# Attention phase: merged side-work generator for late modulation and weight sums, deferred bias scaling, output stores moved to another DMA queue

A Trainium2 kernel in Tile, reviewed for correctness before it was run.

## The reference

~~~python
import math
import jax, jax.numpy as jnp
from jax import lax
import numpy as np
D_MODEL = 1024
BATCH = 1
SEQ = 1024
DEPTH = 1
CHUNK = 64
HEAD_DIM = 64
N_HEADS_FOX = 8
N_HEADS_CHUNK = 8
WIDTH_FOX = N_HEADS_FOX * HEAD_DIM
WIDTH_CHUNK = N_HEADS_CHUNK * HEAD_DIM
LEFT_CHUNKS = 8
BAND_CHUNKS = LEFT_CHUNKS + 1
REL_CLIP = 128
Q_BLOCK = 128
D_FF = 2816
CONV_WIDTH = 3
LN_EPS = 1e-5
N_MOD = 6
PROJ_SIZES = (WIDTH_FOX, WIDTH_FOX, WIDTH_FOX, N_HEADS_FOX,
              WIDTH_CHUNK, WIDTH_CHUNK, WIDTH_CHUNK, D_MODEL, D_MODEL)
PROJ_COLS = sum(PROJ_SIZES)
kernel_name = "fox_chunkattn_gated_hybrid_deepnorm_adaln"
def _layer_norm(x, gain=None, bias=None):
    xf = x.astype(jnp.float32)
    mu = jnp.mean(xf, axis=-1, keepdims=True)
    var = jnp.mean(jnp.square(xf - mu), axis=-1, keepdims=True)
    y = (xf - mu) * lax.rsqrt(var + LN_EPS)
    if gain is not None:
        y = y * gain.astype(jnp.float32) + bias.astype(jnp.float32)
    return y.astype(x.dtype)
def _forgetting_attention(q, k, v, f_logit):
    b, s, h, dh = q.shape
    n_blk = s // Q_BLOCK
    log_f = jax.nn.log_sigmoid(f_logit.astype(jnp.float32))
    cum = jnp.cumsum(log_f, axis=1).transpose(0, 2, 1)
    scale = 1.0 / math.sqrt(dh)
    k_pos = jnp.arange(s)
    q_blocks = q.reshape(b, n_blk, Q_BLOCK, h, dh).transpose(1, 0, 2, 3, 4)
    cum_blocks = cum.reshape(b, h, n_blk, Q_BLOCK).transpose(2, 0, 1, 3)
    neg = jnp.finfo(jnp.float32).min
    def block(args):
        qb, cq, i = args
        q_pos = i * Q_BLOCK + jnp.arange(Q_BLOCK)
        logits = jnp.einsum('bqhd,bkhd->bhqk', qb, k).astype(jnp.float32) * scale
        logits = logits + cq[:, :, :, None] - cum[:, :, None, :]
        mask = k_pos[None, :] <= q_pos[:, None]
        logits = jnp.where(mask[None, None], logits, neg)
        p = jax.nn.softmax(logits, axis=-1).astype(v.dtype)
        return jnp.einsum('bhqk,bkhd->bqhd', p, v)
    out = lax.map(block, (q_blocks, cum_blocks, jnp.arange(n_blk)))
    return out.transpose(1, 0, 2, 3, 4).reshape(b, s, h * dh)
def _chunk_band_attention(q, k, v, rel_table):
    b, s, h, dh = q.shape
    n_c = s // CHUNK
    band = BAND_CHUNKS * CHUNK
    qc = q.reshape(b, n_c, CHUNK, h, dh)
    pad = ((0, 0), (LEFT_CHUNKS, 0), (0, 0), (0, 0), (0, 0))
    kp = jnp.pad(k.reshape(b, n_c, CHUNK, h, dh), pad)
    vp = jnp.pad(v.reshape(b, n_c, CHUNK, h, dh), pad)
    band_idx = jnp.arange(n_c)[:, None] + jnp.arange(BAND_CHUNKS)[None, :]
    kb = kp[:, band_idx].reshape(b, n_c, band, h, dh)
    vb = vp[:, band_idx].reshape(b, n_c, band, h, dh)
    valid = jnp.repeat(band_idx >= LEFT_CHUNKS, CHUNK, axis=1)
    q_off = LEFT_CHUNKS * CHUNK + np.arange(CHUNK)
    rel = np.clip(q_off[:, None] - np.arange(band)[None, :], -REL_CLIP, REL_CLIP) + REL_CLIP
    bias = rel_table[:, rel].astype(jnp.float32)
    scale = 1.0 / math.sqrt(dh)
    logits = jnp.einsum('bcqhd,bckhd->bchqk', qc, kb).astype(jnp.float32) * scale
    logits = logits + bias[None, None]
    logits = jnp.where(valid[None, :, None, None, :], logits, jnp.finfo(jnp.float32).min)
    p = jax.nn.softmax(logits, axis=-1).astype(v.dtype)
    out = jnp.einsum('bchqk,bckhd->bcqhd', p, vb)
    return out.reshape(b, s, h * dh)
def _causal_depthwise_conv(u, w, bias):
    s = u.shape[1]
    up = jnp.pad(u, ((0, 0), (CONV_WIDTH - 1, 0), (0, 0)))
    y = bias
    for j in range(CONV_WIDTH):
        y = y + w[j] * up[:, j:j + s]
    return y
def setup_inputs(seed: int = 0) -> dict:
    key = jax.random.key(seed)
    ks = jax.random.split(key, 20)
    beta = (8.0 * DEPTH) ** -0.25
    f32 = jnp.float32
    nrm = lambda k, shape: jax.random.normal(k, shape, f32)
    col_scale = np.concatenate([
        np.ones(2 * WIDTH_FOX), beta * np.ones(WIDTH_FOX), 0.5 * np.ones(N_HEADS_FOX),
        np.ones(2 * WIDTH_CHUNK), beta * np.ones(WIDTH_CHUNK), np.ones(2 * D_MODEL)]).astype(np.float32)
    w_in = nrm(ks[2], (DEPTH, D_MODEL, PROJ_COLS)) * (D_MODEL ** -0.5) * jnp.asarray(col_scale)
    b_f = jnp.linspace(1.0, 5.0, N_HEADS_FOX, dtype=f32)[None, :] + 0.1 * nrm(ks[3], (DEPTH, N_HEADS_FOX))
    rel_bias = 0.5 * nrm(ks[4], (DEPTH, N_HEADS_CHUNK, 2 * REL_CLIP + 1))
    w_br_fox = nrm(ks[5], (DEPTH, WIDTH_FOX, D_MODEL)) * WIDTH_FOX ** -0.5
    w_br_chunk = nrm(ks[6], (DEPTH, WIDTH_CHUNK, D_MODEL)) * WIDTH_CHUNK ** -0.5
    w_out = nrm(ks[7], (DEPTH, D_MODEL, D_MODEL)) * (D_MODEL ** -0.5) * beta
    w_up = nrm(ks[8], (DEPTH, D_MODEL, 2 * D_FF)) * D_MODEL ** -0.5
    conv_w = 0.3 * nrm(ks[9], (DEPTH, CONV_WIDTH, 2 * D_FF)) + jnp.array([0.0, 0.0, 1.0], f32)[None, :, None]
    conv_b = 0.01 * nrm(ks[10], (DEPTH, 2 * D_FF))
    w_down = nrm(ks[11], (DEPTH, D_FF, D_MODEL)) * (D_FF ** -0.5) * beta
    w_ada = 0.2 * nrm(ks[12], (DEPTH, D_MODEL, N_MOD * D_MODEL)) * D_MODEL ** -0.5
    b_ada = 0.01 * nrm(ks[13], (DEPTH, N_MOD * D_MODEL))
    ln1_g = 1.0 + 0.05 * nrm(ks[14], (DEPTH, D_MODEL))
    ln1_b = 0.01 * nrm(ks[15], (DEPTH, D_MODEL))
    ln2_g = 1.0 + 0.05 * nrm(ks[16], (DEPTH, D_MODEL))
    ln2_b = 0.01 * nrm(ks[17], (DEPTH, D_MODEL))
    x = nrm(ks[0], (BATCH, SEQ, D_MODEL))
    c = nrm(ks[1], (BATCH, D_MODEL))
    return {"x": x, "c": c, "w_in": w_in, "b_f": b_f, "rel_bias": rel_bias,
            "w_br_fox": w_br_fox, "w_br_chunk": w_br_chunk, "w_out": w_out,
            "w_up": w_up, "conv_w": conv_w, "conv_b": conv_b, "w_down": w_down,
            "w_ada": w_ada, "b_ada": b_ada, "ln1_g": ln1_g, "ln1_b": ln1_b,
            "ln2_g": ln2_g, "ln2_b": ln2_b}
def reference(x, c, w_in, b_f, rel_bias, w_br_fox, w_br_chunk, w_out, w_up, conv_w,
              conv_b, w_down, w_ada, b_ada, ln1_g, ln1_b, ln2_g, ln2_b):
    alpha = (2.0 * DEPTH) ** 0.25
    b, s, _ = x.shape
    split_points = list(np.cumsum(PROJ_SIZES)[:-1])
    cond = jax.nn.silu(c)
    for l in range(DEPTH):
        mod = cond @ w_ada[l] + b_ada[l]
        sh1, sc1, g1, sh2, sc2, g2 = jnp.split(mod[:, None, :], N_MOD, axis=-1)
        h = _layer_norm(x) * (1.0 + sc1) + sh1
        proj = h @ w_in[l]
        q_a, k_a, v_a, f_a, q_c, k_c, v_c, gate_a, gate_c = jnp.split(proj, split_points, axis=-1)
        heads_a = lambda t: t.reshape(b, s, N_HEADS_FOX, HEAD_DIM)
        heads_c = lambda t: t.reshape(b, s, N_HEADS_CHUNK, HEAD_DIM)
        o_a = _forgetting_attention(heads_a(q_a), heads_a(k_a), heads_a(v_a), f_a + b_f[l])
        o_c = _chunk_band_attention(heads_c(q_c), heads_c(k_c), heads_c(v_c), rel_bias[l])
        merged = (jax.nn.sigmoid(gate_a) * (o_a @ w_br_fox[l])
                  + jax.nn.sigmoid(gate_c) * (o_c @ w_br_chunk[l]))
        mix = merged @ w_out[l]
        x = _layer_norm(alpha * x + (1.0 + g1) * mix, ln1_g[l], ln1_b[l])
        h = _layer_norm(x) * (1.0 + sc2) + sh2
        u = _causal_depthwise_conv(h @ w_up[l], conv_w[l], conv_b[l])
        a, val = jnp.split(u, 2, axis=-1)
        y = (jax.nn.silu(a) * val) @ w_down[l]
        x = _layer_norm(alpha * x + (1.0 + g2) * y, ln2_g[l], ln2_b[l])
    return x
_drawn_inputs = setup_inputs
def setup_inputs(seed=0):
    import zlib
    import numpy as np
    out = dict(_drawn_inputs(seed))
    spreads = {}
    factors = {'rel_bias': 6.987, 'conv_b': 8.0, 'b_ada': 6.538, 'ln1_b': 5.338, 'ln2_b': 5.76}
    for name, (base, spread) in spreads.items():
        noise = np.random.default_rng([zlib.crc32(name.encode()), seed]).standard_normal(out[name].shape)
        drawn = base * np.exp(spread * noise) if base else spread * noise
        out[name] = __import__('jax').numpy.asarray(drawn.astype(out[name].dtype))
    for name, factor in factors.items():
        out[name] = (out[name] * factor).astype(out[name].dtype)
    return out
~~~

## The kernel before

This version passed the check below.

Parts that the change does not touch are left out, as marked.

~~~python
import math
from functools import partial
from itertools import chain, count, cycle
from contextlib import ExitStack
import numpy as np
import concourse.bass as bass
import concourse.tile as tile
from concourse import mybir
from concourse._compat import with_exitstack
F32 = mybir.dt.float32
F32R = mybir.dt.float32r
AF = mybir.ActivationFunctionType
ALU = mybir.AluOpType
PSUM = bass.MemoryType.PSUM
DRAM = bass.MemoryType.DRAM
P = 128
S = 1024
D = 1024
NT = S // P
KD = D // P
H = 512
DFF = 2816
NFF = DFF // P
NHEAD = 8
DH = 64
ALPHA = 2.0 ** 0.25
EPS = 1e-5
SCALE = 1.0 / math.sqrt(DH)
NEG = -1e30
BIG = 3e38
HEAD = 8
EARLY = 3
NPAIR = NFF // 2
FIRST = 4
LAST = 6
ROWS = 4
@with_exitstack
def body(ctx, tc, a, out):
# ... lines 39 to 44 left out
    def opened(**kw):
        cm = tc.tile_pool(reuse_waits="tile", **kw)
        return cm, cm.__enter__()
    const = ctx.enter_context(tc.tile_pool(name="const", bufs=1))
    small = ctx.enter_context(tc.tile_pool(name="small", bufs=4))
    dram = ctx.enter_context(tc.tile_pool(name="dram", bufs=1, space=DRAM))
    wp = ctx.enter_context(tc.tile_pool(name="wp", bufs=2))
    edge = ctx.enter_context(tc.tile_pool(name="edge", bufs=1, side="right"))
    po.memset(edge.tile([P, 56], F32, name="edge", tag="edge"), 0.0)
    def ctile(name, shape, src=None, dt=F32):
        t = const.tile(shape, dt, name=name, tag=name)
# ... lines 56 to 70 left out
    od = dram.tile([2, 8, P, H], F32, name="od", tag="od")
    gd = dram.tile([2, 16, P, H], F32, name="gd", tag="gd")
    xd = dram.tile([NT, P, D], F32, name="xd", tag="xd")
    hx = dram.tile([KD, P, H], F32, name="hx", tag="hx")
    md = dram.tile([HEAD, 2, P, H], F32, name="md", tag="md")
    yd = dram.tile([NPAIR, 2, P, S], F32, name="yd", tag="yd")
    sd = dram.tile([NPAIR, 3, P, H], F32, name="sd", tag="sd")
    td = dram.tile([NPAIR, 4, P, H], F32, name="td", tag="td")
    wd = dram.tile([HEAD, 4, P, H], F32, name="wd", tag="wd")
    fd = dram.tile([NHEAD * NT, P], F32, name="fd", tag="fd")
    rd = dram.tile([2 * NHEAD, S], F32, name="rd", tag="rd")
    def load_w(src, shape):
        st = wp.tile(shape, F32, name=nm("ws"), tag="ws")
        sy.dma_start(out=st, in_=src)
        return st
    def split(st, shape, pool=None):
        n = 2 if pool is None else 1
        hi = (pool or wp).tile(shape, F32R, name=nm("wh"), tag="wh", bufs=n)
        lo = (pool or wp).tile(shape, F32R, name=nm("wl"), tag="wl", bufs=n)
# ... lines 90 to 94 left out
    def split_scaled(pool, tag, src, row, dst, eng=None):
        st = pool.tile([P, D], F32, name=nm("ws"), tag=tag, bufs=2 if tag == "ws" else 1)
# ... lines 97 to 101 left out
    def norm_scale(src, n=2, st=None):
        if st is None:
            st = small.tile([P, n, 6], F32, name=nm("st"), tag=f"st{n}", bufs=4 if n == 2 else 1)
            for i in range(n):
                ve.bn_stats(out=st[:, i, :], in_=src[:, i * D // n : (i + 1) * D // n])
        mv = small.tile([P, 2], F32, name=nm("mv"), tag="mv")
        ve.bn_aggr(out=mv, in_=st.rearrange("p a b -> p (a b)"))
        v = small.tile([P, 1], F32, name=nm("v"), tag="v")
        ve.tensor_scalar_add(v, mv[:, 1:2], EPS)
        sd = small.tile([P, 1], F32, name=nm("sd"), tag="sd")
        se.activation(out=sd, in_=mv[:, 1:2], func=AF.Sqrt, bias=epst[:, 0:1])
        y = small.tile([P, 1], F32, name=nm("y"), tag="y")
        ve.reciprocal(out=y, in_=sd)
        t = small.tile([P, 1], F32, name=nm("t"), tag="t")
        ve.scalar_tensor_tensor(out=t, in0=y, scalar=v, in1=y, op0=ALU.mult, op1=ALU.mult)
        ve.tensor_scalar(out=t, in0=t, scalar1=-0.5, scalar2=1.5, op0=ALU.mult, op1=ALU.add)
        r = small.tile([P, 1], F32, name=nm("r"), tag="r")
        ve.tensor_tensor(out=r, in0=y, in1=t, op=ALU.mult)
        return mv, r
    def normalise(dst, src, on_act=False, st=None):
        mv, r = norm_scale(src, 2, st)
        if on_act:
            b = small.tile([P, 1], F32, name=nm("nb"), tag="nb")
            ve.scalar_tensor_tensor(out=b, in0=mv[:, 0:1], scalar=-1.0, in1=r, op0=ALU.mult, op1=ALU.mult)
            se.activation(out=dst, in_=src, func=AF.Identity, scale=r, bias=b)
        else:
            ve.tensor_scalar(out=dst, in0=src, scalar1=mv[:, 0:1], scalar2=r, op0=ALU.subtract, op1=ALU.mult)
    def ada_src(v, c0, n):
        return a["w_ada"][:, v * D + c0 : v * D + c0 + n].rearrange("(k p) n -> p k n", p=P)
    def ada_acc(acc, k, w):
        if k == 0:
            ve.tensor_scalar_mul(acc, w, cond[:, 0:1])
        else:
            ve.scalar_tensor_tensor(out=acc, in0=w, scalar=cond[:, k : k + 1], in1=acc, op0=ALU.mult, op1=ALU.add)
    def ada_bias(ps, v, c0, n, plus_one):
        sl = slice(v * KD + c0 // P, v * KD + (c0 + n) // P)
        ps = ps[:, 0 : n // P]
        if plus_one:
            ve.scalar_tensor_tensor(out=modc[:, sl], in0=ps, scalar=1.0, in1=bada[:, sl], op0=ALU.add, op1=ALU.add)
        else:
            ve.tensor_tensor(out=modc[:, sl], in0=ps, in1=bada[:, sl], op=ALU.add)
    def ada_sums(ps, acc, n):
        for j in range(n // P):
            pe.matmul(ps[:, j : j + 1], acc[:, j * P : (j + 1) * P], ones[:, 0:1], start=True, stop=True)
    def ada_fold(ps, acc, v, c0, n, plus_one):
        ada_sums(ps, acc, n)
        ada_bias(ps, v, c0, n, plus_one)
# ... lines 149 to 156 left out
    def spread_row(pool, psp, v, row, scale=1.0):
        for half in range(2):
            ps = psp.tile([P, H], F32, name=nm("psrow"), tag="mm")
            for j in range(4):
                c = pool.tile([P, P], F32, name=nm("gc"), tag="gc", bufs=2)
# ... lines 162 to 166 left out
    def transposed(psp, tag, tmpp, tiles, js, dst, sc, sh, lo_engs, hb=2):
        for i, j in enumerate(js):
            ps = psp.tile([P, H], F32, name=nm("pst"), tag=tag)
            for t in range(4):
                pe.transpose(ps[:, t * P : (t + 1) * P], tiles[t][:, j * P : (j + 1) * P], ident)
            h32 = tmpp.tile([P, H], F32, name=nm("h32"), tag="h32", bufs=hb)
# ... lines 173 to 177 left out
    def mm3(ps, wh, wl, xh, xl, start, stop):
        pe.matmul(ps, wh, xh, start=start, stop=False)
        pe.matmul(ps, wh, xl, start=False, stop=False)
        pe.matmul(ps, wl, xh, start=False, stop=stop)
    def halves(half):
        return slice(half * H, (half + 1) * H)
    order = [c for p in zip(range(HEAD), range(HEAD, 2 * HEAD)) for c in p] + list(range(2 * HEAD, NFF))
    h1_cm, h1p = opened(name="h1", bufs=1)
    h1h = [h1p.tile([P, S], F32R, name=f"h1h{k}", tag=f"h1h{k}") for k in range(KD)]
    h1l = [h1p.tile([P, S], F32R, name=f"h1l{k}", tag=f"h1l{k}") for k in range(KD)]
    es = ExitStack()
    pmm = es.enter_context(tc.tile_pool(name="pmm", bufs=3, space=PSUM, reuse_waits="tile"))
    pss = es.enter_context(tc.tile_pool(name="pss", bufs=2, space=PSUM, reuse_waits="tile"))
    pst = es.enter_context(tc.tile_pool(name="pst", bufs=2, space=PSUM, reuse_waits="tile"))
    pso = es.enter_context(tc.tile_pool(name="pso", bufs=1, space=PSUM, reuse_waits="tile"))
# ... lines 193 to 195 left out
    class Stream:
        def __init__(self, units):
# ... lines 198 to 201 left out
            self.gen = None
        def load(self):
            if self.pl < len(self.parts) and self.pl - self.ps < 2:
                _, (src, shape) = self.parts[self.pl]
# ... lines 206 to 217 left out
        def prime(self, u):
            while len(self.ready.get(u, [])) < len(self.units[u].parts):
                if not self.loaded:
                    self.load()
                assert self.split()
        def step(self):
            unit = self.units[self.cur]
            if self.gen is None:
                self.prime(self.cur)
                self.gen = unit.run(self.ready.pop(self.cur, []))
            cost = next(self.gen, None)
            if cost is None:
                self.live -= len(unit.parts)
                self.gen = None
                self.cur += 1
                cost = 0.0
                self.load()
            else:
                self.load()
                self.split()
            return cost
        def finish(self, upto):
            while self.cur < upto:
                self.step()
    class Unit:
        def __init__(self, parts, run, cost):
            self.parts, self.run, self.cost = parts, run, cost
    zf = const.tile([P, NT, NHEAD], F32, name="zf", tag="zf")
    v_now = {}
    qk = {}
    stores = []
    def begun():
        while stores:
            stores.pop(0)()
    def unit_v(br, grp):
        n = 264 if (br, grp) == (1, 0) else 256
        def run(ws):
            tiles = [ap0.tile([P, 2, NT, P], F32R, name=nm("vs"), tag="vs", bufs=3) for _ in range(2)]
            v_now[br, grp] = tiles
            for t in range(NT):
                ps = pmm.tile([P, H], F32, name=nm("psv"), tag="mm")
                for k in range(KD):
                    wh, wl = ws[k // 4]
                    xh, xl = h1h[k][:, t * P : (t + 1) * P], h1l[k][:, t * P : (t + 1) * P]
                    r = (wh[:, k % 4, :], wl[:, k % 4, :])
# ... lines 263 to 265 left out
                for i in range(2):
                    src = ps[:, i * P : (i + 1) * P].rearrange("p (h d) -> p h d", h=2)
                    se.copy(out=tiles[i][:, :, t, 0:DH], in_=src)
                    ve.tensor_sub(out=tiles[i][:, :, t, DH:P], in0=src, in1=tiles[i][:, :, t, 0:DH])
                if n == 264:
                    ve.tensor_tensor(out=zf[:, t, :], in0=ps[:, 256:264], in1=bfr[:, t, :], op=ALU.add)
                yield 2.6
        parts = [(a[f"w_v{br}{grp}"][kk], [P, 4, n]) for kk in range(2)]
        return Unit(parts, run, 20.8)
    def run_f(_):
        n = NT * NHEAD
        z = zf.rearrange("p t h -> p (t h)")
        na = fp.tile([P, n], F32, name="na", tag="na", bufs=1)
        mn = fp.tile([P, n], F32, name="mn", tag="mn", bufs=1)
# ... lines 280 to 285 left out
        ps = pst.tile([P, H], F32, name="psf", tag="t")
        pe.matmul(ps[:, 0:n], tri, mn, start=True, stop=True)
        ps2 = pst.tile([P, H], F32, name="psf2", tag="t")
        pe.matmul(ps2[:, 0:n], ones, mn, start=True, stop=True)
        off = fp.tile([P, NT, NHEAD], F32, name="off", tag="off", bufs=1)
# ... lines 291 to 294 left out
        cum = fp.tile([P, NHEAD, NT], F32, name="cum", tag="cum", bufs=1)
        ve.tensor_tensor(out=cum.rearrange("p h t -> p t h"), in0=ps[:, 0:n].rearrange("p (t h) -> p t h", t=NT),
                         in1=off, op=ALU.add)
        ps3 = pst.tile([P, H], F32, name="psf3", tag="t")
        pe.transpose(ps3[0:n, 0:P], cum.rearrange("p h t -> p (h t)"), ident)
        fr = fp.tile([n, P], F32, name="fr", tag="fr", bufs=1)
        se.mul(out=fr, in_=ps3[0:n, 0:P], mul=-1.0 / SCALE)
        sy.dma_start(out=fd, in_=fr)
        yield 1.0
    def qk_tiles(ip, which):
        dst = [ap0.tile([P, S], F32R, name=nm("qm"), tag=("qs", "m1")[which], bufs=4) for _ in range(2)]
        qk.setdefault(ip, []).append(dst)
        return dst
    def qk_half(dst, w, half):
        sl = halves(half)
        ps = pmm.tile([P, H], F32, name=nm("psq"), tag="mm")
        for k in range(KD):
# ... lines 312 to 314 left out
        for i in range(2):
            own, other = slice(i * DH, (i + 1) * DH), slice((1 - i) * DH, (2 - i) * DH)
            se.copy(out=dst[i][own, sl], in_=ps[own, :])
            ve.tensor_sub(out=dst[i][other, sl], in0=ps[own, :], in1=dst[i][own, sl])
        yield 2.6
    def unit_qk(ip, *which):
        def run(ws):
            dst = [qk_tiles(ip, w) for w in which]
            for half in range(2):
                for i in range(len(which)):
                    yield from qk_half(dst[i], ws[i], half)
        return Unit([(a["w_qk"][2 * ip + w], [P, KD, P]) for w in which], run, 10.4 * len(which))
    gates = iter([2 * c + b for c in range(KD) for b in range(2)])
    def unit_g():
        gi = next(gates)
        def run(ws):
            wh, wl = ws[0]
            for half in range(2):
                sl = halves(half)
                ps = pmm.tile([P, H], F32, name=nm("psg"), tag="mm")
                for k in range(KD):
# ... lines 336 to 338 left out
                sg = ap0.tile([P, H], F32, name=nm("sg"), tag="sg", bufs=2)
                se.activation(out=sg, in_=ps, func=AF.Tanh, scale=0.5)
                stores.append(partial(sy.dma_start, out=gd[half, gi], in_=sg))
                yield 2.6
        return Unit([(a["w_g"][gi], [P, KD, P])], run, 10.4)
    def prep(ip, i):
        br, pr = divmod(ip, 4)
        h = 2 * pr + i
        q, m = qk[ip]
        m1 = m[i]
        m2 = ap.tile([P, S], F32R, name=nm("m2"), tag="m2", bufs=2)
        sy.dma_start(out=m2[0:DH, :].bitcast(F32), in_=m1[DH:P, :].bitcast(F32))
        sy.dma_start(out=m2[DH:P, :].bitcast(F32), in_=m1[0:DH, :].bitcast(F32))
        if br == 0:
            b = ap.tile([P, S], F32, name=nm("fb"), tag="bias")
            sy.dma_start(out=b, in_=fd.rearrange("(h t) s -> h (t s)", h=NHEAD)[h].partition_broadcast(P))
        else:
            b = ap.tile([P, 640], F32, name=nm("cb"), tag="bias")
            sy.dma_start(out=b, in_=a["rel_t"][h])
            ve.tensor_scalar_mul(b, b, 1.0 / SCALE)
            po.memset(b[0:DH, 576:640], NEG)
            po.memset(b[DH:P, 0:64], NEG)
        return q[i], m1, m2, b, br, h
    def first_block(br, qi):
        return 0 if br == 0 else max(0, qi - 4)
    masks = {}
    def masked(n, i):
        (ip, hi, g), qi = steps[n], 2 * steps[n][2] + i
        if ip < 4 and (n, i) not in masks:
            fm = ap.tile([P, P], F32, name=nm("fm"), tag="fm", bufs=5)
            po.tensor_tensor(out=fm, in0=heads[ip, hi][3][:, qi * P : (qi + 1) * P], in1=cmask, op=ALU.add)
            masks[n, i] = fm
        return masks.get((n, i))
    def scores(n_, i):
        (ip, hi_, g), hd = steps[n_], heads[steps[n_][:2]]
        q, m1, m2, bias, br, h = hd
        qi = 2 * g + i
        lo = first_block(br, qi)
        nk = (qi + 1 - lo) * P
        st = ap.tile([P, S], F32, name=nm("s"), tag="s", bufs=3)
        if nk <= H:
            parts = [(0, max(nk, 256), nk)]
        elif nk == 640 and br == 1:
            parts = [(0, 384, 384), (384, 256, 256)]
        else:
            parts = [(0, H, H), (H, max(nk - H, 256), nk - H)]
        prev = None
        for off, n, used in parts:
            ps = pss.tile([P, H], F32, name=nm("pss"), tag="s")
            qt = q[:, qi * P : (qi + 1) * P]
            ks = slice(lo * P + off, lo * P + off + n)
            pe.matmul(ps[:, 0:n], qt, m1[:, ks], start=True, stop=False)
            pe.matmul(ps[:, 0:n], qt, m2[:, ks], start=False, stop=True)
            if br == 0:
                cut = qi * P - off
                segs = [(0, min(used, cut), bias[:, off : off + min(used, cut)])] if cut > 0 else []
                if cut < used:
                    segs.append((cut, used, masked(n_, i)))
            else:
                base = 640 - nk + off
                segs = [(0, used, bias[:, base : base + used])]
            for s0_, s1_, b in segs:
                mnew = small.tile([P, 1], F32, name=nm("mx"), tag="mx", bufs=8)
# ... lines 402 to 409 left out
    def inverted(ip):
        n = 4 * NT
        ps = pst.tile([P, H], F32, name=nm("psr"), tag="t")
        pe.transpose(ps[0:n, 0:P], sums[:, 2 * ip * NT : 2 * ip * NT + n], ident)
        rt = ap.tile([n, P], F32, name=nm("rt"), tag="rt", bufs=1)
        ve.reciprocal(out=rt, in_=ps[0:n, 0:P])
        sy.dma_start(out=rd[2 * ip : 2 * ip + 4].rearrange("h (t s) -> (h t) s", t=NT), in_=rt)
    def pv_span(br, g):
        j0 = first_block(br, 2 * g)
        return j0, 2 * g + 2 - j0
    def pv_tiles(br, g):
        return [ap.tile([P, 2, 4, 256], F32R, name=nm("pt"), tag="pt", bufs=2) for _ in range((pv_span(br, g)[1] + 3) // 4)]
    def probs(hd, g, i, st, pt):
        br = hd[4]
        qi = 2 * g + i
        lo = first_block(br, qi)
        j0, nj = pv_span(br, g)
        for j in range(j0, 2 * g + 2):
            if j < lo or j > qi:
                ve.memset(pt[(j - j0) // 4][:, :, (j - j0) % 4, i * P : (i + 1) * P].bitcast(F32), 0.0)
        j = lo
        while j <= qi:
            r = (j - j0) % 4
            nb = min(4 - r, qi + 1 - j)
            ps = pst.tile([P, H], F32, name=nm("pst"), tag="t")
# ... lines 435 to 442 left out
    def weighted(hd, g, which, pt, o32):
        br, h = hd[4], hd[5]
        vs = v_now[br, h // 4][h % 4 // 2]
        j0, nj = pv_span(br, g)
        ps = pso.tile([P, H], F32, name=nm("pso"), tag="o")
        for j in range(nj):
            for c in range(2):
                pe.matmul(ps[:, 0:256], vs[:, h % 2, j0 + j, :], pt[j // 4][:, c, j % 4, :], start=j == 0 and c == 0,
                          stop=j == nj - 1 and c == 1)
        own, other = slice(which * DH, (which + 1) * DH), slice((1 - which) * DH, (2 - which) * DH)
        tmp = ap.tile([P, 256], F32, name=nm("ot"), tag="ot", bufs=1)
        se.copy(out=tmp[own, :], in_=ps[other, 0:256])
        ve.tensor_tensor(out=o32[own, g % 2 * 256 : (g % 2 + 1) * 256], in0=ps[own, 0:256], in1=tmp[own, :], op=ALU.add)
    def late_modulation():
        pieces = [(v, half, k) for v in (2, 4, 3, 5) for half in range(2) for k in range(KD)]
        ws = {}
        def load(n):
            if n < len(pieces):
                v, half, k = pieces[n]
                ws[n] = ap.tile([P, 1, H], F32, name=nm("wa"), tag="wa", bufs=2)
                sy.dma_start(out=ws[n], in_=ada_src(v, half * H, H)[:, k : k + 1, :])
        load(0)
        yield
        load(1)
        yield
        yield
        for n, (v, half, k) in enumerate(pieces):
            w = ws.pop(n)[:, 0, :]
            if k == 0:
                acc = ap.tile([P, H], F32, name=nm("acc"), tag="acc", bufs=1)
                se.mul(out=acc, in_=w, mul=cond[:, 0:1])
            else:
                se.mul(out=w, in_=w, mul=cond[:, k : k + 1])
                po.tensor_tensor(out=acc, in0=acc, in1=w, op=ALU.add)
            yield
            load(n + 2)
            if k == KD - 1:
                ps = pmm.tile([P, H], F32, name=nm("psada"), tag="mm")
                ada_sums(ps, acc, H)
                yield
                ada_bias(ps, v, half * H, H, v != 3)
            yield
    def four(steps, srcs, dst):
        x = ap.tile([P, 4, H], F32, name=nm("dr"), tag="dr", bufs=1)
        for r in range(2):
            sy.dma_start(out=x[:, 2 * r : 2 * r + 2, :], in_=srcs[r])
        yield
        yield
        yield
        for n, (o, p, q, op) in enumerate(steps):
            po.tensor_tensor(out=x[:, o, :], in0=x[:, p, :], in1=x[:, q, :], op=op)
            if n:
                yield
        sy.dma_start(out=dst.rearrange("j p n -> p j n"), in_=x)
        yield
        yield
    def down_sums():
        sub = ALU.subtract
        for i in range(NPAIR):
            srcs = [a["w_down"][order[2 * i + r]].rearrange("p (j n) -> p j n", j=2) for r in range(2)]
            yield from four(((0, 1, 0, sub), (1, 3, 1, sub), (3, 3, 0, sub), (2, 2, 3, sub)), srcs, td[i])
    def up_sums():
        sub = ALU.subtract
        for c in range(HEAD):
            srcs = [a["w_up"][2 * c + b].rearrange("p (j k) n -> p j (k n)", j=2) for b in range(2)]
            yield from four(((3, 2, 3, ALU.add), (2, 0, 2, sub), (0, 3, 0, sub), (1, 1, 0, sub)), srcs, wd[c])
# ... lines 509 to 519 left out
    first_units = [unit_qk(4, 0, 1), Unit([], run_f, 1.0)]
    groups = [make() for _, make in plan]
    stream = Stream(first_units + [u for grp in groups for u in grp] + [unit_g()])
    xt = [(s1 if t < 4 else s0).tile([P, D], F32, name=f"xt{t}", tag=f"xt{t}") for t in range(NT)]
    W = 256
# ... lines 525 to 527 left out
    def load_ada(v, c):
        aw[v, c] = s1.tile([P, KD, W], F32, name=nm("wa"), tag=f"wa{v}", bufs=3)
        sy.dma_start(out=aw[v, c], in_=ada_src(v, c * W, W))
    def small_ps():
        return pss.tile([P, H], F32, name=nm("psada"), tag="s")
# ... lines 533 to 537 left out
    for c in range(4):
        for v in (0, 1):
            load_ada(v, c)
        if c == 0:
            stream.load()
            stream.load()
    tri = ctile("tri", [P, P], a["tri"])
    cmask = ctile("cmask", [P, P], a["cmask"])
# ... lines 546 to 553 left out
    for c in range(4):
        row = None
        if c < ROWS:
            row = s1.tile([1, W], F32, name=nm("row"), tag="row", bufs=2)
            ada_row(small_ps(), row, aw[0, c], W)
        for v in (0, 1):
            if v or row is None:
                acc = s1.tile([P, W], F32, name=nm("acc"), tag=f"acc{v}", bufs=1)
                for k in range(KD):
                    ada_acc(acc, k, aw[v, c][:, k, :])
                ada_fold(small_ps(), acc, v, c * W, W, v == 1)
        if row is not None:
            ada_turn(small_ps(), row, 0, c * W, W, False)
        first_turned(0, (2 * c, 2 * c + 1))
    v_ws = []
    for kk in range(2):
        shape = v_unit.parts[kk][1]
        hi = fp.tile(shape, F32R, name=nm("wh"), tag=f"wh{kk}")
        lo = fp.tile(shape, F32R, name=nm("wl"), tag=f"wl{kk}")
        se.copy(out=hi, in_=v_raw[kk])
        po.tensor_sub(out=lo, in0=v_raw[kk], in1=hi)
        v_ws.append((hi, lo))
    s1_cm.__exit__(None, None, None)
    ap0 = es.enter_context(tc.tile_pool(name="attn0", bufs=4, reuse_waits="tile"))
# ... lines 578 to 580 left out
    for _ in range(4):
        next(v_gen)
    for t in range(4, NT):
        normalise(xt[t], xt[t], True)
# ... lines 585 to 587 left out
    for _ in v_gen:
        pass
    stream.finish(len(first_units))
    f_cm.__exit__(None, None, None)
    ap_cm, ap = opened(name="attn", bufs=2)
    steps = [(ip, i, g) for ip, _ in plan for i in range(2) for g in range(4)]
    heads = {}
    def ensure(n):
        if n < len(steps):
            ip, i, _ = steps[n]
            if (ip, i) not in heads:
                heads[ip, i] = prep(ip, i)
    def cost_of(n):
        ip, _, g = steps[n]
        return 0.62 * pv_span(ip // 4, g)[1]
    ensure(0)
    sts = {(0, i): scores(0, i) for i in range(2)}
    o_now = {}
    done = len(first_units)
    beside = late_modulation()
    aside = chain(up_sums(), down_sums())
    for u, (ip, _) in enumerate(plan):
        upto = done + len(groups[u])
        fill = sum(x.cost for x in groups[u])
        main = sum(cost_of(n) for n in range(8 * u, 8 * u + 8))
        spent = passed = 0.0
        for n in range(8 * u, 8 * u + 8):
            ip, i, g = steps[n]
            hd = heads[ip, i]
            pt = pv_tiles(ip // 4, g)
            for qt in range(2):
                if n + 1 < len(steps):
                    nip, ni, ng = steps[n + 1]
                    if (nip, ni) not in heads:
                        while (nip not in qk or len(qk[nip]) < 2 or stream.cur <= done + 1) and nip != ip:
                            spent += stream.step()
                        ensure(n + 1)
                    sts[n + 1, qt] = scores(n + 1, qt)
                probs(hd, g, qt, sts.pop((n, qt)), pt)
                passed += 0.5 * cost_of(n)
                while stream.cur < upto and spent * main < passed * fill:
                    spent += stream.step()
                    begun()
                    next(beside, None)
                    next(aside, None)
            if g % 2 == 0 and i == 0:
                o_now[ip, g // 2] = ap.tile([P, H], F32, name=nm("o32"), tag="o32", bufs=2)
            weighted(hd, g, i, pt, o_now[ip, g // 2])
            if i == 1 and g % 2 == 1:
                stores.append(partial(sy.dma_start, out=od[g // 2, ip], in_=o_now.pop((ip, g // 2))))
            if n + 2 < len(steps) and steps[n + 2][:2] in heads:
                for qt in range(2):
                    masked(n + 2, qt)
            if g == 1:
                m = n + 3
                if m < len(steps):
                    nip = steps[m][0]
                    if nip == ip or (nip in qk and len(qk[nip]) == 2 and stream.cur >= done + 2):
                        ensure(m)
        stream.finish(upto)
        done = upto
        qk.pop(ip)
        if u % 2:
            inverted(ip - 1)
    begun()
    for _ in chain(beside, aside):
# ... lines 654 to 656 left out
    convp = g1p.tile([P, 2 * NFF, 4], F32, name="convp", tag="convp")
    se.dma_start(out=convp, in_=a["conv_p"])
    g1row = g1p.tile([P, D], F32, name="g1row", tag="g1row")
    o_cm, op_ = opened(name="o", bufs=1, side="right")
    def load_o(half, os_, pairs, pool, tag, bufs, rpool, rtag):
        for i in pairs:
            st = pool.tile([P, 2, H], F32, name=nm("ost"), tag=tag, bufs=bufs)
            sy.dma_start(out=st, in_=od[half, i : i + 2].rearrange("b p s -> p b s"))
            rt = rpool.tile([P, 2, H], F32, name=nm("ort"), tag=rtag, bufs=4)
            for h in range(2):
                row = rd.rearrange("(p h) s -> h p s", h=2)[h, i : i + 2, halves(half)]
                sy.dma_start(out=rt[h * DH : (h + 1) * DH], in_=row.partition_broadcast(DH))
            ve.tensor_tensor(out=st, in0=st, in1=rt, op=ALU.mult)
            hi = op_.tile([P, 2, H], F32R, name=nm("oh"), tag=f"oh{i}")
            lo = op_.tile([P, 2, H], F32R, name=nm("ol"), tag=f"ol{i}")
# ... lines 672 to 675 left out
    o0, o1 = {}, {}
    load_o(0, o0, (4, 6, 2), ap0, "qs", 4, ap0, "m1")
    stream.finish(len(stream.units))
    begun()
    load_o(0, o0, (0,), ap0, "qs", 4, ap0, "m1")
    es.close()
    h1_cm.__exit__(None, None, None)
    def operands(pool, name):
        return [[pool.tile([P, H], F32R, name=f"{name}{c}{k}", tag=f"{name}{c}{k}") for c in range(2)] for k in range(4)]
    ha_cm, hap = opened(name="ha", bufs=1)
    h_11, h_21 = operands(hap, "ha"), operands(hap, "hb")
    mxp = ctx.enter_context(tc.tile_pool(name="mxp", bufs=6, space=PSUM, reuse_waits="tile"))
# ... lines 688 to 692 left out
    def raw(c, b, pool, tag, eng=sy):
        if (c, b) not in raws:
            st = pool.tile([P, KD, P], F32, name=nm("ws"), tag=tag, bufs=2)
            eng.dma_start(out=st, in_=a["w_up"][2 * c + b])
            raws[c, b] = [st[:, 0:4, :], st[:, 4:8, :]]
        return raws[c, b]
    def summed(c, sl, pool, tag):
        if (c, sl.start) not in raws:
            st = pool.tile([P, 2, H], F32, name=nm("ws"), tag=tag, bufs=2)
            sy.dma_start(out=st, in_=wd[c, sl].rearrange("j p n -> p j n"))
            raws[c, sl.start] = [st[:, i, :].rearrange("p (k n) -> p k n", k=4) for i in range(2)]
        return raws[c, sl.start]
    def operand(slot, tmp, x, y=None, op=None, eng=ve, lo=po):
        w = slot([P, 2, 4, P], F32R)
        if y is not None:
            t = tmp.tile([P, 4, P], F32, name=nm("wt"), tag="ht", bufs=2 if tmp is mxb else 4)
# ... lines 709 to 713 left out
    def product(w, h, ps=None):
        on = ps is not None
        if not on:
            ps = mxp.tile([P, H], F32, name=nm("psu"), tag="mm")
        for k in range(4):
            for a_, b_ in ((0, 0), (0, 1), (1, 0)):
                first = k == 0 and (a_, b_) == (0, 0) and not on
                pe.matmul(ps, w[:, a_, k, :], h[k][b_], start=first, stop=k == 3 and a_ == 1, skip_group_check=on)
        return ps
    def head_slot(shape, dt):
        tag = ("wh", "wl")[next(slots) % 2]
        return wp.tile(shape, dt, name=nm(tag), tag=tag)
    readied = []
    def ready(c):
        if c < HEAD:
            w11, w12 = raw(c, 0, wp, "ws")
            raws.clear()
            lo = ve if c >= EARLY else po
            readied.append((operand(head_slot, mxb, w11, lo=lo), operand(head_slot, mxb, w12, lo=lo)))
    def head(c):
        w11, w12 = readied.pop(0)
        p1 = None
        for i in range(2):
            ps = product((w11, w12)[i], (h_11, h_21)[i])
            if c < EARLY:
                t = mxb.tile([P, H], F32, name=nm("mc"), tag="h32", bufs=4)
            else:
                t = yp.tile([P, H], F32, name=nm("mc"), tag="mc", bufs=3)
# ... lines 742 to 748 left out
    if True:
        def merge(half, os_, beside):
            ms = []
            held = {}
            def branch(c, b):
                if c not in held:
                    sg = mx.tile([P, 2, H], F32, name=nm("sgl"), tag="sgl", bufs=2)
                    sy.dma_start(out=sg, in_=gd[half, 2 * c : 2 * c + 2].rearrange("b p s -> p b s"))
                    held[c] = (split_w(a["w_br"][c], [P, KD, P], mx if c % 3 == 2 else None), sg)
                (bh, bl), sg = held[c]
                ps = mxp.tile([P, H], F32, name=nm("psb"), tag="mm")
                for k in range(4):
                    kk = 4 * b + k
                    mm3(ps, bh[:, kk, :], bl[:, kk, :], os_[kk][0], os_[kk][1], k == 0, k == 3)
                ve.scalar_tensor_tensor(out=sg[:, b, :], in0=sg[:, b, :], scalar=1.0, in1=ps, op0=ALU.add, op1=ALU.mult)
            for c in range(KD):
                branch(c, 1)
                branch(c, 0)
                sg = held.pop(c)[1]
                ve.tensor_tensor(out=sg[:, 0, :], in0=sg[:, 0, :], in1=sg[:, 1, :], op=ALU.add)
                mh = mx.tile([P, H], F32R, name=nm("mh"), tag=f"mh{c}", bufs=1)
                ml = mx.tile([P, H], F32R, name=nm("ml"), tag=f"ml{c}", bufs=1)
                se.copy(out=mh, in_=sg[:, 0, :])
                ve.tensor_sub(out=ml, in0=sg[:, 0, :], in1=mh)
                ms.append((mh, ml))
                for _ in range(2):
                    next(beside, None)
            return ms
        def mix(half, ms, beside, wide=None):
            ps = [
                [(mxt if t == 3 else mxp).tile([P, H], F32, name=nm("psm"), tag="tt" if t == 3 else "mm") for _ in range(2)]
# ... lines 780 to 791 left out
            for k in (0, 1, 2, 3, 4, 5, 6, 7) if wide else range(KD):
                last = wide and k >= KD - 4
                pool = wide if last else wp
                w = split_scaled(mx, next(tags), a["w_out"][k], g1row,
                                 [pool.tile([P, D], F32R, name=nm(g), tag=g) for g in ("wh", "wl")], po if last else ve)
# ... lines 797 to 807 left out
        def residual(half, ps):
            xs = []
            for t in range(4):
                tt = 4 * half + t
                xx = mx.tile([P, D], F32, name=nm("xr"), tag="xr", bufs=4)
# ... lines 813 to 820 left out
        def norms(half, xs, xn):
# ... lines 822 to 829 left out
            for xx in xs:
                x2 = mxb.tile([P, D], F32, name=nm("x2"), tag="x2", bufs=4)
# ... lines 832 to 834 left out
        def turned(tiles, j):
            ps = mxt.tile([P, H], F32, name=nm("pst"), tag="tt")
            for t in range(4):
                pe.transpose(ps[:, t * P : (t + 1) * P], tiles[t][:, j * P : (j + 1) * P], ident)
            h32 = mxb.tile([P, H], F32, name=nm("h32"), tag="h32", bufs=4)
# ... lines 840 to 842 left out
        def put(dst, x, y=None, op=None, e=(ve, ve, po), pool=mxb, n=2):
            if y is not None:
                t = pool.tile([P, H], F32, name=nm("ht"), tag="ht", bufs=n)
# ... lines 846 to 849 left out
            return x
        def turned_0(tiles):
            for j in range(4):
                x, y = turned(tiles, j), turned(tiles, j + 4)
# ... lines 854 to 857 left out
        def turned_1(tiles):
            for j in range(4):
                h11, h21 = [th.tile([P, H], F32, name=nm("hf"), tag="hf", bufs=4) for _ in range(2)]
# ... lines 861 to 871 left out
        l1g = mx.tile([P, D], F32, name="l1g", tag="l1g", bufs=1)
        l1b = mx.tile([P, D], F32, name="l1b", tag="l1b", bufs=1)
# ... lines 874 to 900 left out
    g2row = g1p.tile([P, D], F32, name="g2row", tag="g1row")
# ... lines 902 to 912 left out
    def slot(shape, dt):
        i = next(slots) % 9
        if i in (0, 5):
            return wp.tile(shape, dt, name=nm("wh"), tag="wh")
        if i in (1, 6):
            return wp.tile(shape, dt, name=nm("wl"), tag="wl")
        return ff.tile(shape, dt, name=nm("wx"), tag="wx", bufs=5)
    fu_cm, fu = opened(name="fu", bufs=2)
    us = [[fu.tile([P, S + 2], F32, name=f"u{i}{b}", tag=f"u{i}{b}", bufs=1) for b in range(2)] for i in range(2)]
# ... lines 922 to 925 left out
    def conv(c, b, y, u):
        cp = convp[:, 2 * c + b, :]
        ps = cvp.tile([P, S], F32, name=nm("pcv"), tag="cv")
# ... lines 929 to 937 left out
    def stored(eng=sy):
# ... lines 939 to 945 left out
        s2, s3, s4 = [yp.tile([P, H], F32, name=nm("sc"), tag="mc", bufs=3) for _ in range(3)]
# ... lines 947 to 957 left out
    class Block:
        def __init__(self, c):
            self.c = c
            self.early = c < HEAD
            if self.early:
                self.s2, self.s1 = summed(c, slice(0, 4, 3), hbp, "fs")
                self.w3, self.w7 = summed(c, slice(1, 3), wp, "ws")
                self.w22 = ff.tile([P, 4, P], F32, name=nm("s0"), tag="ht", bufs=4)
# ... lines 966 to 971 left out
            if self.early:
                self.p1 = fu.tile([P, H], F32, name=nm("p1"), tag="p1", bufs=2)
                sy.dma_start(out=self.p1, in_=md[c, 0])
                sy.dma_start(out=self.ua0, in_=md[c, 1])
        def first(self):
# ... lines 977 to 987 left out
            s1 = ff.tile([P, 4, P], F32, name=nm("s1"), tag="ht", bufs=4)
            ve.tensor_tensor(out=s1, in0=self.w21, in1=self.w22, op=ALU.add)
            self.s2 = ff.tile([P, 4, P], F32, name=nm("s2"), tag="ht", bufs=4)
# ... lines 991 to 1005 left out
        def second(self):
# ... lines 1007 to 1019 left out
            y = yp.tile([P, S], F32, name=nm("y"), tag="y", bufs=3)
# ... lines 1021 to 1061 left out
    bank_a = [mxp.tile([P, H], F32, name=nm("psd"), tag="mm") for _ in range(4)]
    bank_b = [mxp.tile([P, H], F32, name=nm("psd"), tag="mm") for _ in range(2)]
    bank_b += [mxt.tile([P, H], F32, name=nm("psd"), tag="tt") for _ in range(2)]
    firsts = []
    for i in range(FIRST):
        g = parted(slot([P, 2, H], F32R), loaded(hbp.tile([P, H], F32, name=nm("gs"), tag="fs", bufs=2), a_src("P1", i)))
        d = parted(slot([P, 2, H], F32R), loaded(wp.tile([P, H], F32, name=nm("ws"), tag="ws"), b_src(i, 0, 0)))
# ... lines 1069 to 1076 left out
    with tc.tile_pool(name="dn", bufs=2, reuse_waits="tile") as dn:
        def pair(p, i):
            srcs = (a_src(p, i), td[i, "P5 P7 P4 P6".split().index(p)] if p in ("P5", "P6", "P7", "P4") else
                    b_src(i, *{"P1": (0, 0), "P3": (1, 1), "P2": (1, 0)}[p]))
            return [parted(dn.tile([P, 2, H], F32R, name=nm("op"), tag="op", bufs=20),
                           loaded(dn.tile([P, H], F32, name=nm("rw"), tag="rw", bufs=9), src)) for src in srcs]
        def kept(name, ps):
            tiles = []
            for t in range(4):
                x = dn.tile([P, H], F32, name=nm(name), tag=f"{name}{t}", bufs=1)
# ... lines 1087 to 1107 left out
        stats = [dn.tile([P, 2, 6], F32, name=nm("st"), tag="st", bufs=8) for _ in range(NT)]
# ... lines 1109 to 1113 left out
        for p in products:
# ... lines 1115 to 1131 left out
            if p == "P5":
                l2g = dn.tile([P, D], F32, name="l2g", tag="l2g", bufs=1)
                l2b = dn.tile([P, D], F32, name="l2b", tag="l2b", bufs=1)
                sy.dma_start(out=l2g, in_=a["ln2_g"].partition_broadcast(P))
                sy.dma_start(out=l2b, in_=a["ln2_b"].partition_broadcast(P))
                for t in range(NT):
                    ys.append(loaded(dn.tile([P, D], F32, name=nm("yt"), tag="yt", bufs=8), xd[t]))
# ... lines 1139 to 1141 left out
            for t in range(4):
                for w in ws:
                    down(ps, t, w, False, w is ws[-1], not fresh)
                if p == "P4":
                    z = dn.tile([P, H], F32, name=nm("z"), tag="z", bufs=2)
# ... lines 1147 to 1211 left out
def kernel(**inputs):
# ... lines 1213 to 1216 left out
    aps = {
        k[3:]: nc.dram_tensor(k, v.shape, mybir.dt.from_np(v.dtype), kind="ExternalInput").ap()
        for k, v in arrays.items()
    }
    out = nc.dram_tensor("out_0", (S, D), F32, kind="ExternalOutput").ap()
# ... lines 1222 to 1226 left out
~~~

## The change

The change replaces two interleaved background generators, one for the late adaLN vectors and one for the up/down weight sums, with a single `side_work` that alternates the two over a double-buffered 1 MiB tile. The larger loads stay two groups ahead, so the engines should find their data ready. Scaling of the chunk-attention bias moves from `prep` to just before the head's first scores, so VectorE does not wait early on that load. Gate and attention-output stores go to the Activation DMA queue, and the reciprocal tile shares the mask tag to pay for the extra buffer.

~~~diff
--- before.py
+++ after.py
@@ -337,9 +337,9 @@
                     if k == 3:
                         yield 2.6
                 sg = ap0.tile([P, H], F32, name=nm("sg"), tag="sg", bufs=2)
                 se.activation(out=sg, in_=ps, func=AF.Tanh, scale=0.5)
-                stores.append(partial(sy.dma_start, out=gd[half, gi], in_=sg))
+                se.dma_start(out=gd[half, gi], in_=sg)
                 yield 2.6
         return Unit([(a["w_g"][gi], [P, KD, P])], run, 10.4)
     def prep(ip, i):
         br, pr = divmod(ip, 4)
@@ -354,19 +354,24 @@
             sy.dma_start(out=b, in_=fd.rearrange("(h t) s -> h (t s)", h=NHEAD)[h].partition_broadcast(P))
         else:
             b = ap.tile([P, 640], F32, name=nm("cb"), tag="bias")
             sy.dma_start(out=b, in_=a["rel_t"][h])
+            unscaled.append(b)
+        return q[i], m1, m2, b, br, h
+    unscaled = []
+    def scaled():
+        while unscaled:
+            b = unscaled.pop(0)
             ve.tensor_scalar_mul(b, b, 1.0 / SCALE)
             po.memset(b[0:DH, 576:640], NEG)
             po.memset(b[DH:P, 0:64], NEG)
-        return q[i], m1, m2, b, br, h
     def first_block(br, qi):
         return 0 if br == 0 else max(0, qi - 4)
     masks = {}
     def masked(n, i):
         (ip, hi, g), qi = steps[n], 2 * steps[n][2] + i
         if ip < 4 and (n, i) not in masks:
-            fm = ap.tile([P, P], F32, name=nm("fm"), tag="fm", bufs=5)
+            fm = ap.tile([P, P], F32, name=nm("fm"), tag="fm", bufs=4)
             po.tensor_tensor(out=fm, in0=heads[ip, hi][3][:, qi * P : (qi + 1) * P], in1=cmask, op=ALU.add)
             masks[n, i] = fm
         return masks.get((n, i))
     def scores(n_, i):
@@ -410,9 +415,9 @@
     def inverted(ip):
         n = 4 * NT
         ps = pst.tile([P, H], F32, name=nm("psr"), tag="t")
         pe.transpose(ps[0:n, 0:P], sums[:, 2 * ip * NT : 2 * ip * NT + n], ident)
-        rt = ap.tile([n, P], F32, name=nm("rt"), tag="rt", bufs=1)
+        rt = ap.tile([P, P], F32, name=nm("rt"), tag="fm", bufs=4)[0:n, :]
         ve.reciprocal(out=rt, in_=ps[0:n, 0:P])
         sy.dma_start(out=rd[2 * ip : 2 * ip + 4].rearrange("h (t s) -> (h t) s", t=NT), in_=rt)
     def pv_span(br, g):
         j0 = first_block(br, 2 * g)
@@ -452,61 +457,62 @@
         own, other = slice(which * DH, (which + 1) * DH), slice((1 - which) * DH, (2 - which) * DH)
         tmp = ap.tile([P, 256], F32, name=nm("ot"), tag="ot", bufs=1)
         se.copy(out=tmp[own, :], in_=ps[other, 0:256])
         ve.tensor_tensor(out=o32[own, g % 2 * 256 : (g % 2 + 1) * 256], in0=ps[own, 0:256], in1=tmp[own, :], op=ALU.add)
-    def late_modulation():
-        pieces = [(v, half, k) for v in (2, 4, 3, 5) for half in range(2) for k in range(KD)]
-        ws = {}
+    def side_work():
+        sub = ALU.subtract
+        ups = ((3, 2, 3, ALU.add), (2, 0, 2, sub), (0, 3, 0, sub), (1, 1, 0, sub))
+        downs = ((0, 1, 0, sub), (1, 3, 1, sub), (3, 3, 0, sub), (2, 2, 3, sub))
+        sums_ = [(ups, a["w_up"][2 * c : 2 * c + 2].rearrange("b p (j k) n -> p b j (k n)", j=2), wd[c]) for c in range(HEAD)]
+        for i in range(NPAIR):
+            srcs = [a["w_down"][order[2 * i + r]].rearrange("p (j n) -> p j n", j=2) for r in range(2)]
+            sums_.append((downs, srcs, td[i]))
+        vecs = [(v, half, q) for v in (2, 4, 3, 5) for half in range(2) for q in range(2)]
+        groups = [g for pair in zip(sums_, vecs) for g in pair] + sums_[len(vecs) :]
+        tiles, due = {}, []
         def load(n):
-            if n < len(pieces):
-                v, half, k = pieces[n]
-                ws[n] = ap.tile([P, 1, H], F32, name=nm("wa"), tag="wa", bufs=2)
-                sy.dma_start(out=ws[n], in_=ada_src(v, half * H, H)[:, k : k + 1, :])
+            if n < len(groups):
+                x = tiles[n] = ap.tile([P, 4, H], F32, name=nm("dr"), tag="dr", bufs=2)
+                if n % 2 and n < 2 * len(vecs):
+                    v, half, q = groups[n]
+                    sy.dma_start(out=x, in_=ada_src(v, half * H, H)[:, 4 * q : 4 * q + 4, :])
+                else:
+                    srcs = groups[n][1]
+                    for r in range(2):
+                        sy.dma_start(out=x[:, 2 * r : 2 * r + 2, :], in_=srcs[r] if isinstance(srcs, list) else srcs[:, r])
         load(0)
         yield
         load(1)
         yield
-        yield
-        for n, (v, half, k) in enumerate(pieces):
-            w = ws.pop(n)[:, 0, :]
-            if k == 0:
-                acc = ap.tile([P, H], F32, name=nm("acc"), tag="acc", bufs=1)
-                se.mul(out=acc, in_=w, mul=cond[:, 0:1])
+        for n, group in enumerate(groups):
+            x = tiles.pop(n)
+            if n % 2 and n < 2 * len(vecs):
+                v, half, q = group
+                if q == 0:
+                    acc = ap.tile([P, H], F32, name=nm("acc"), tag="acc", bufs=1)
+                for j in range(4):
+                    k = 4 * q + j
+                    se.mul(out=x[:, j, :] if k else acc, in_=x[:, j, :], mul=cond[:, k : k + 1])
+                    if k:
+                        po.tensor_tensor(out=acc, in0=acc, in1=x[:, j, :], op=ALU.add)
+                    if j % 2:
+                        yield
+                if q:
+                    ps = pmm.tile([P, H], F32, name=nm("psada"), tag="mm")
+                    ada_sums(ps, acc, H)
+                    due.append(partial(ada_bias, ps, v, half * H, H, v != 3))
             else:
-                se.mul(out=w, in_=w, mul=cond[:, k : k + 1])
-                po.tensor_tensor(out=acc, in0=acc, in1=w, op=ALU.add)
+                while due:
+                    due.pop()()
+                for j, (o, p, q, op) in enumerate(group[0]):
+                    po.tensor_tensor(out=x[:, o, :], in0=x[:, p, :], in1=x[:, q, :], op=op)
+                    if j % 2:
+                        yield
+                sy.dma_start(out=group[2].rearrange("j p n -> p j n"), in_=x)
+                yield
+                yield
+            load(n + 2)
             yield
-            load(n + 2)
-            if k == KD - 1:
-                ps = pmm.tile([P, H], F32, name=nm("psada"), tag="mm")
-                ada_sums(ps, acc, H)
-                yield
-                ada_bias(ps, v, half * H, H, v != 3)
-            yield
-    def four(steps, srcs, dst):
-        x = ap.tile([P, 4, H], F32, name=nm("dr"), tag="dr", bufs=1)
-        for r in range(2):
-            sy.dma_start(out=x[:, 2 * r : 2 * r + 2, :], in_=srcs[r])
-        yield
-        yield
-        yield
-        for n, (o, p, q, op) in enumerate(steps):
-            po.tensor_tensor(out=x[:, o, :], in0=x[:, p, :], in1=x[:, q, :], op=op)
-            if n:
-                yield
-        sy.dma_start(out=dst.rearrange("j p n -> p j n"), in_=x)
-        yield
-        yield
-    def down_sums():
-        sub = ALU.subtract
-        for i in range(NPAIR):
-            srcs = [a["w_down"][order[2 * i + r]].rearrange("p (j n) -> p j n", j=2) for r in range(2)]
-            yield from four(((0, 1, 0, sub), (1, 3, 1, sub), (3, 3, 0, sub), (2, 2, 3, sub)), srcs, td[i])
-    def up_sums():
-        sub = ALU.subtract
-        for c in range(HEAD):
-            srcs = [a["w_up"][2 * c + b].rearrange("p (j k) n -> p j (k n)", j=2) for b in range(2)]
-            yield from four(((3, 2, 3, ALU.add), (2, 0, 2, sub), (0, 3, 0, sub), (1, 1, 0, sub)), srcs, wd[c])
     plan = [
         (4, lambda: [unit_qk(5, 0), unit_qk(5, 1), unit_g(), unit_g()]),
         (5, lambda: [unit_qk(6, 0), unit_qk(6, 1), unit_v(1, 1)]),
         (6, lambda: [unit_qk(7, 0), unit_qk(7, 1), unit_g(), unit_g()]),
@@ -600,13 +606,13 @@
     def cost_of(n):
         ip, _, g = steps[n]
         return 0.62 * pv_span(ip // 4, g)[1]
     ensure(0)
+    scaled()
     sts = {(0, i): scores(0, i) for i in range(2)}
     o_now = {}
     done = len(first_units)
-    beside = late_modulation()
-    aside = chain(up_sums(), down_sums())
+    beside = side_work()
     for u, (ip, _) in enumerate(plan):
         upto = done + len(groups[u])
         fill = sum(x.cost for x in groups[u])
         main = sum(cost_of(n) for n in range(8 * u, 8 * u + 8))
@@ -621,21 +627,22 @@
                     if (nip, ni) not in heads:
                         while (nip not in qk or len(qk[nip]) < 2 or stream.cur <= done + 1) and nip != ip:
                             spent += stream.step()
                         ensure(n + 1)
+                    if steps[n][:2] != steps[n + 1][:2]:
+                        scaled()
                     sts[n + 1, qt] = scores(n + 1, qt)
                 probs(hd, g, qt, sts.pop((n, qt)), pt)
                 passed += 0.5 * cost_of(n)
                 while stream.cur < upto and spent * main < passed * fill:
                     spent += stream.step()
                     begun()
                     next(beside, None)
-                    next(aside, None)
             if g % 2 == 0 and i == 0:
                 o_now[ip, g // 2] = ap.tile([P, H], F32, name=nm("o32"), tag="o32", bufs=2)
             weighted(hd, g, i, pt, o_now[ip, g // 2])
             if i == 1 and g % 2 == 1:
-                stores.append(partial(sy.dma_start, out=od[g // 2, ip], in_=o_now.pop((ip, g // 2))))
+                stores.append(partial(se.dma_start, out=od[g // 2, ip], in_=o_now.pop((ip, g // 2))))
             if n + 2 < len(steps) and steps[n + 2][:2] in heads:
                 for qt in range(2):
                     masked(n + 2, qt)
             if g == 1:
@@ -649,9 +656,9 @@
         qk.pop(ip)
         if u % 2:
             inverted(ip - 1)
     begun()
-    for _ in chain(beside, aside):
+    for _ in beside:
         pass
     ap_cm.__exit__(None, None, None)
     g1_cm, g1p = opened(name="g1", bufs=1, side="right")
     convp = g1p.tile([P, 2 * NFF, 4], F32, name="convp", tag="convp")
~~~

## The check

The check is the build for the chip, then a run in the instruction-level simulator with its race detector on. The run must end, and the outputs must be finite and agree with the reference within bounds. The ways it can end:

A. it passes
B. a data race: two accesses to the same memory (SBUF, PSUM or DRAM) that nothing orders, a PSUM bank conflict among them
C. a semaphore race: a wait that different increments can meet, or an increment or clear that is not ordered with a wait and can change what the wait sees
D. deadlock or hang: instructions wait on each other for ever, whether the build finds the cycle, the simulator stops, or the run times out
E. NaN or inf turns up in an output or on the way
F. wrong values: finite, but they differ from the reference by more than the check allows
G. a read of memory that was never written or still holds another tile's data, or an access out of bounds
H. the build refuses the kernel: no space, an operand or instruction that the hardware rules do not allow, or a check of the builder such as low-precision accumulation
I. the chip stops the program with an error

## The review, before the run

**SBUF space (least trusted).** `dr` goes from one to two 8 KiB tiles, and `wa` (2 x 2 KiB) disappears. `fm` drops from five to four 512 B slots, and `rt` no longer has its own 512 B. The net growth is 8 - 4 - 0.5 - 0.5 = +3 KiB per partition.

Visible tiles before the change:
- `h1` 64 KiB and `attn0` 24+16+16+4 = 60 KiB.
- `wp` 6 x 4224 B = 24.75 KiB.
- `attn` 66 KiB: m2 8, bias 8, fm 2.5, s 12, rt 0.5, pt 16, ot 1, wa 4, acc 2, dr 8, o32 4.

That is 214.75 KiB, plus roughly 5 KiB for `const`, `small` and `edge`. The earlier version built, so the allocator's limit must lie near the 224 KiB the Trainium skill's SBUF page gives as active. After the change the total is about 223 KiB. It fits by roughly 1 KiB on this estimate, but the constants are partly hidden.

**`dr` slots.** `load(0)` and `load(1)` fill both. `load(n + 2)` comes after every access to tile n, including the store `sy.dma_start(out=group[2]...)`. Only tile n+1 is then live, so program order is feasible.

**Group list.** There are 8 + 11 = 19 sums and 4·2·2 = 16 vectors. Indices 0..31 alternate and 32..34 are sums. The test `n % 2 and n < 2 * len(vecs)` is the same in `load` and in the loop, so index 33 is a sum in both. The inner name `groups` is local and leaves the outer list alone.

**Vectors.** q=0 allocates `acc` and q=1 continues it with k=4..7. The summation order is unchanged. The next `acc` needs its single slot only after `ada_sums` was issued.

`due` is emptied at the start of the following sum group. The last vector is 31 and group 32 is a sum, so no bias is lost. The `pmm` tile waits one yield, as before. It plus one stream tile is two of three banks.

**Sums.** `srcs[:, r]` of `"b p (j k) n -> p b j (k n)"` is [P, 2, 512], the same view as the old per-b rearrange. The op tables and the destinations `wd[c]`, `td[i]` are unchanged. `for _ in beside` drains the generator before `ap_cm.__exit__`, so `modc`, `wd` and `td` are complete before later phases.

**Deferred bias.** Head 0 is handled by `ensure(0)` then `scaled()`. Later heads are prepared at g==1 or by `ensure(n + 1)`. The test `steps[n][:2] != steps[n + 1][:2]` runs `scaled()` before `scores(n + 1, qt)`. Each tile is popped once, so it is scaled once. `masked` touches only ip < 4, whose bias is never scaled. The two bias slots hold the current and next heads.

**`fm` with `rt`.** After step n, masks n+1 have been consumed and two masks for n+2 are live. `rt` is the third live tile of four. Its write needs only sums of finished steps, so later masks waiting behind it close no cycle. `rt` is sliced to `[0:n, :]` with n=32, and the reciprocal and store use only those rows, so there is no unwritten read.

**Stores.** `se.dma_start(out=gd[half, gi], in_=sg)` follows the Tanh that writes `sg`. Tile orders the reuse of both `sg` slots after the transfer. `od` and `gd` are DRAM pool tiles, so the later sync-queue loads get a semaphore. `o32` has two slots. `begun()` still runs after the loop, so the last `od` store is issued.

**Race and semaphore checks.** All new accesses go through tracked tiles, with no manual semaphore. Bias multiply and memsets overlap on one tile, which the tracker orders.

**Numerics.** The same operations run on the same operands and no dtype changes.

A 0.86, B 0.01, C 0.01, D 0.03, E 0.01, F 0.02, G 0.01, H 0.05, I 0.00.
Forecast: A.

## The result

The version passed the check. It also gave the right result on a Trainium2 chip.

## Why

The version passed the check and was right on the chip. No run with a part left out is shown, so each point below rests on the code.

**The `dr` slots.** The tag has two slots. `load(0)` and `load(1)` fill them before the loop. In trip n, `load(n + 2)` comes after the last access to tile n: the GpSimd adds for a vector group, the store `sy.dma_start(out=group[2].rearrange("j p n -> p j n"), in_=x)` for a sum group. In a fixed issue order with the load ahead of that store, the load would wait for the slot of tile n while the store stood behind it in the sync queue. In such a fixed order that is the shape of a slot deadlock (not run).

**The group list.** There are 8 + 11 = 19 sums and 16 vectors, hence 35 groups. Odd indices below 32 are vectors, and the loader and the worker use the same test. Without `n < 2 * len(vecs)`, group 33 would be unpacked as a vector.

**The late vectors.** `k = 4 * q + j` covers 0 to 3 and then 4 to 7, so the sum has the same terms in the same order as before. The last vector is group 31, and group 32 empties `due`. Had the list ended on a vector, its `ada_bias` would never have been issued.

The PSUM tile held for `due` takes one of three `pmm` banks. The visible stream units hold one tile at a time, even when `stream.finish(upto)` runs several steps before the generator resumes.

**The deferred bias.** At `g == 1`, `m = n + 3` is block 0 of the next head, so `ensure(m)` prepares only that head. The test `steps[n][:2] != steps[n + 1][:2]` then runs `scaled()` ahead of that head's first scores. Head 0 has its own `scaled()` after `ensure(0)`. Without one of these calls the bias would be read eight times too small and without its `NEG` blocks, giving finite wrong values (not run).

**`rt` among the masks.** When `inverted` is called after step n, the masks of step n+1 have had their readers issued, because `scores(n + 1, qt)` is in step n. At most two masks, for n+2, still await readers. `rt` is then at most the third tile of four. With two slots and two such masks, the reciprocal would wait for readers that come later in code (not run). Only rows `[0:n, :]`, 32 of them, are written and read.

**Stores on the other queue.** `se.dma_start(out=gd[half, gi], in_=sg)` follows the Tanh that writes `sg`. The `od` store follows, in code, the VectorE add that completes `o32`. For the data of these two stores, ScalarE therefore waits only for work that stands earlier in code. Tile orders slot reuse and the later reads of the DRAM tiles `gd` and `od`; no semaphore is written by hand in the lines shown.

**The end of the phase.** `for _ in beside` drains the generator before `ap_cm.__exit__`. Without the drain, late `td` entries could be read without ever having been written.

**Space.** The visible change is +8 KiB for `dr`, -4 for `wa`, -0.5 for `fm` and -0.5 for `rt`, so +3 KiB per partition. The build accepted it. The visible tiles of the earlier version already come to about 214 KiB (the review's 214.75 sizes all six `wp` slots for 264 columns, though the 264-wide `hi` and `lo` tiles shown are in `fp`), more than the roughly 208 KiB usable that the Trainium skill's page "SBUF — State Buffer" gives, so the limit in force lies higher.

The evidence does not settle the exact limit, the remaining margin, or the order the scheduler chose. It also does not show whether the change made the kernel faster.

## On a chip

The chip run gave the right result, which closes the value question for the inputs used but shows no timing. One thing a chip can punish is a GpSimd instruction reading partitions that another core wrote just before (the Trainium skill's page "GPSIMD Engine Reference"); the GpSimd chains shown in `side_work` read and write the same partitions, so of the earlier GpSimd results each core reads only its own. For the lines left out, nothing shown says more than that the run was right.

## The review in hindsight

The forecast was right. The steps that decided it were the net count "+3 KiB per partition", the remark that at each `load(n + 2)` "Only tile n+1 is then live", and the count that group 32 is a sum, so the last `ada_bias` is issued.

Two steps were thinner than they looked. The margin "roughly 1 KiB" rests on "roughly 5 KiB for `const`, `small` and `edge`", which is partly a guess, and on 224 KiB, the active size, as the limit, which the earlier build made plausible but did not prove. The review marked that place as least trusted, so the weight was in proportion.

The stores moved to the Activation queue were checked for data order, but it was not traced whether ScalarE, now waiting for the VectorE add into `o32`, could close a cycle. For the data the store needs, the code answers it: the add in `weighted` and the copy it needs both stand before the store.

## What to carry to other kernels

When two background generators are merged, write out the group list with real indices, check that loader and worker classify every index alike, and check that the last deferred action still has a trip that issues it. When a prefetch is deepened, find the last access to the old tile and make sure it does not depend on the next load; where both use one DMA queue in a fixed issue order, the load must also stand after it in code. When a step is deferred, find for every first reader the call that must come before it, the very first one included. When tags are shared to save space, count the live tiles at the moment the guest tile is written.
